# A change to a kernel

A Trainium2 kernel in raw Bass. Each change is traced through the code before it is run; then its result is given, and at the end why.

## The inputs

From the reference program:

~~~python
D_MODEL = 2048
BATCH = 1
SEQ = 256
DEPTH = 1
GRID_W = 64
CTX_LEN = 256
EPS = 1e-6
N_MOD = 6
D_MIX = D_MODEL
D_FOURIER = D_MIX // 2
N_FOURIER_GROUPS = 4
FOURIER_GROUP = D_FOURIER // N_FOURIER_GROUPS
D_SSM = D_MIX - D_FOURIER
SSM_HEAD_DIM = 64
SSM_HEADS = D_SSM // SSM_HEAD_DIM
SSM_GROUPS = 2
SSM_STATE = 128
SSM_CONV = 3
SSM_CHUNK = 128
D_BC = SSM_GROUPS * SSM_STATE
D_XBC = D_SSM + 2 * D_BC
OFF_Z = D_FOURIER
OFF_XBC = OFF_Z + D_SSM
OFF_DT = OFF_XBC + D_XBC
D_IN_PROJ = OFF_DT + 2 * SSM_HEADS
PEER_HEADS = 8
PEER_TOPK = 16
PEER_N_KEYS = 128
PEER_EXPERTS = PEER_N_KEYS * PEER_N_KEYS
PEER_KEY_DIM = 128
PEER_HALF = PEER_KEY_DIM // 2
PEER_TOKEN_BLOCK = 128
kernel_name = 'fourier_ssd_peer_hybrid_dit'
~~~

The reference program's inputs, by name, type and shape:

~~~text
x: float32 [1, 256, 2048]
c: float32 [1, 2048]
ctx: float32 [1, 256, 2048]
c_ctx: float32 [2048]
w_mod: float32 [1, 2048, 12288]
b_mod: float32 [1, 12288]
g_pre_mix: float32 [1, 2048]
g_post_mix: float32 [1, 2048]
g_pre_ffn: float32 [1, 2048]
g_post_ffn: float32 [1, 2048]
w_in: float32 [1, 2048, 3616]
w_fmix: float32 [1, 4, 256, 256]
conv_w: float32 [1, 3, 1536]
conv_b: float32 [1, 1536]
dt_bias_f: float32 [1, 16]
dt_bias_b: float32 [1, 16]
a_log_f: float32 [1, 16]
a_log_b: float32 [1, 16]
d_skip_f: float32 [1, 16]
d_skip_b: float32 [1, 16]
ssm_norm_w: float32 [1, 1024]
w_out: float32 [1, 2048, 2048]
w_query: float32 [1, 2048, 1024]
sub_keys_1: float32 [1, 8, 128, 64]
sub_keys_2: float32 [1, 8, 128, 64]
expert_u: float32 [1, 16384, 2048]
expert_v: float32 [1, 16384, 2048]
~~~

## The kernel

This version passes the check below. Parts that the changes do not touch are left out, as marked.

~~~python
from contextlib import ExitStack
import concourse.bass as bass
from concourse import mybir
F32 = mybir.dt.float32
U32 = mybir.dt.uint32
ALU = mybir.AluOpType
ACT = mybir.ActivationFunctionType
AX = mybir.AxisListType
P = 128
D = 2048
KT = D // P
NQ = 512
# ... lines 13 to 16 left out
GROUPS = 4
# ... lines 18 to 28 left out
TAILS, MORE_TAILS = 4, 8
MASKED = -1e30
LOWEST = -3.0e38
C_C, C_CTX, C_BMOD, C_GPM, C_GQM, C_GPF, C_GQF, C_CW, C_CB, C_NW = 0, 16, 32, 128, 144, 160, 176, 192, 228, 240
NCOL = 248
K_ID, K_ONE, K_TU, K_TL, K_MF, K_MB = range(6)
NCST = 6
KIB = 256
RING = ([("scale", n) for n in range(4)]
        + [("in", OFF_XBC + n * NQ) for n in range(3)]
        + [("in", n * NQ) for n in range(4)]
        + [("out", n * NQ) for n in range(4)]
        + [("query", n * NQ) for n in range(2)])
R_XBC, R_FZ, R_OUT, R_QUERY = 4, 7, 11, 15
AHEAD = 4
SHIFTS = 8
# ... lines 45 to 53 stand in the diff
KEYS_AFTER, PAIRS_AFTER = 1, 5
FIRST_KEYS_AFTER, FIRST_PAIRS_AFTER, FIRST_WEIGHTS_AFTER = 4, 9, 3
LAST_ON_DVE = (8, 10, 12, 14)
LAST_ON_PE = [j for j in range(TOPK) if j not in LAST_ON_DVE]
STATES = [(2, 0), (3, 0), (3, 1), (2, 1), (0, 0), (1, 1)]
def lead(m):
    return LEAD - LEAD_LOSS * m // (UNITS * TOPK)
def u_before(m):
    return TOPK if m == 0 else min(UNITS * TOPK, m + lead(m))
def build(nc, x, ctx_in, w_mod, w_in, w_fmix, w_out, w_query, k1t, k2t, expert_u, expert_v,
          cols_in, rows_in, cst_in, dft_in, iota_in, out):
    with ExitStack() as ctx:
        arena = ctx.enter_context(nc.sbuf_tensor("arena", [P, 207 * KIB], F32))
        PS = ctx.enter_context(nc.psum_tensor("PS", [P, 8, NQ], F32))
        def sem(name):
            return ctx.enter_context(nc.semaphore(name))
        def at(kib, words):
            assert int(kib * KIB) + words <= 207 * KIB
            return arena[:, int(kib * KIB):int(kib * KIB) + words]
# ... lines 73 to 75 left out
        xrow = [at(64 + 8 * t, D) for t in range(2)]
        fmix = at(64, 2048).rearrange("p (g b n) -> p g b n", g=GROUPS, b=2)
        dt_raw, dt_abs, dt, adt, cum, wst, ecum, dec = [at(72 + 0.5 * i, 128) for i in range(8)]
        dtpart = betapart = at(78, 512)
        dtw = at(76, 512).rearrange("p (k h) -> p k h", k=KT)
        hT = at(80, 8192).rearrange("p (s k t) -> p s k t", s=2, k=KT)
        SFA, SFB, SBA, SBB = [at(96 + 4 * i, 1024) for i in range(4)]
        PQ = at(80, 1024).rearrange("p (b n) -> p b n", b=2)
# ... lines 84 to 91 stand in the diff
        xn = [at(162 + 8 * t, D) for t in range(2)]
        xs = at(136, 4096).rearrange("p (t c) -> p t c", t=4)
        brow = at(152, 1024).rearrange("p (t g n) -> p t g n", t=4, g=2)
        BT = at(156, 1024).rearrange("p (g t) -> p g t", g=2)
        CT = at(160, 512).rearrange("p (g t) -> p g t", g=2)
        frow = [at(162 + 4 * t, 1024) for t in range(2)]
        zrow = [at(170 + 4 * t, 1024) for t in range(2)]
        catS = at(162, 2048).rearrange("p (k t) -> p k t", k=8)
# ... lines 100 to 110 left out
        dft = at(178, 1536).rearrange("p (b m n) -> p b m n", b=2, m=3)
# ... lines 112 to 136 left out
        cols = small(NCOL)
# ... lines 138 to 174 left out
        mid_in, late_in = sem("mid_in"), sem("late_in")
# ... lines 176 to 179 left out
        act_order, dve_order, pool_order = sem("act_order"), sem("dve_order"), sem("pool_order")
# ... lines 181 to 189 left out
        tail_used, col_ps = sem("tail_used"), sem("col_ps")
# ... lines 191 to 195 left out
        w_ready, st_ps, st_used, y_ps, y_used, y_init = sem("w_ready"), sem("st_ps"), sem("st_used"), sem("y_ps"), sem("y_used"), sem("y_init")
        o_ps, o_used = sem("o_ps"), sem("o_used")
        pq_ps, pq_evac, at_ps, at_evac, yf_ps, yf_evac = sem("pq_ps"), sem("pq_evac"), sem("at_ps"), sem("at_evac"), sem("yf_ps"), sem("yf_evac")
        yg_ready, gsq_ready, gvar_ready, gstd_ready, yn_ready, yt_ps, yt_evac = [sem(n) for n in (
            "yg_ready", "gsq_ready", "gvar_ready", "gstd_ready", "yn_ready", "yt_ps", "yt_evac")]
        wo_ps, wo_evac = sem("wo_ps"), sem("wo_evac")
        vec_ready, rows_ps, rows_evac = sem("vec_ready"), sem("rows_ps"), sem("rows_evac")
        dram_out, grow_in = sem("dram_out"), sem("grow_in")
        yvar_ready, ystd_ready, x1_ready, xsq_ready, xvar_ready, xstd_ready, h2_ready = [sem(n) for n in (
            "yvar_ready", "ystd_ready", "x1_ready", "xsq_ready", "xvar_ready", "xstd_ready", "h2_ready")]
        h2T_ps, h2T_evac, q_ps, q_evac, keys_zero, sc_ps, sc_evac = [sem(n) for n in (
            "h2T_ps", "h2T_evac", "q_ps", "q_evac", "keys_zero", "sc_ps", "sc_evac")]
# ... lines 208 to 212 left out
        u_used, v_used, coef_ready, pool_go = sem("u_used"), sem("v_used"), sem("coef_ready"), sem("pool_go")
# ... lines 214 to 219 left out
        def chain(eng, order):
            count = [0]
            def step(ins):
                count[0] += 1
                ins.then_inc(order, 1)
                eng.wait_ge(order, count[0])
            return step
        N_SMALL = 4
        @block.sync
        def _(sp):
# ... lines 230 to 254 left out
            for dst, src in ((cols, cols_in), (cst[:, 0:K_TU], cst_in[:, 0:K_TU]), (rowv, rows_in.to_broadcast([P, 128])), (fixed, iota_in)):
# ... lines 256 to 268 left out
                    sp.wait_ge(mod_ps, 4)
                else:
                    sp.wait_ge(xt_ps, 16)
                src = w_mod[2 * P * i:2 * P * (i + 1), 0:D].rearrange("(k p) n -> p k n", p=P)
                sp.dma_start(shift_slot[i % 3], src).then_inc(shift_in[i % 3], 16)
            ring_load(R_XBC + 1)
            sp.wait_ge(xn_ready, 2)
            sp.dma_start(dtw, w_in.rearrange("(k p) n -> p k n", p=P)[:, :, OFF_DT:OFF_DT + 32]).then_inc(mid_in, 16)
# ... lines 277 to 284 stand in the diff
                src = cum_dram[r0:r0 + HEADS, :].rearrange("h l -> (h l)").unsqueeze(0).to_broadcast([P, HEADS * P])
                sp.dma_start(E[d], src).then_inc(decay_in[d], 16)
            def rows_store(stage, r0, r1):
                sp.wait_ge(rows_evac, stage)
                sp.dma_start(rows_dram[r0:r1, :], rowsT[r0:r1, :]).then_inc(dram_out, 16)
                sp.wait_ge(dram_out, 16 * stage + 16)
            def grow_load(v):
                src = rows_dram[KT * v:KT * v + KT, :].rearrange("k p -> (k p)").unsqueeze(0).to_broadcast([P, D])
                sp.dma_start(Grow[v], src).then_inc(grow_in, 16)
            sp.wait_ge(cum_ready, 2)
            sp.dma_start(cum_dram, cumT).then_inc(dram_out, 16)
            ring_load(R_FZ + 1)
            sp.wait_ge(dram_out, 16)
            sp.wait_ge(tail_used, 4 * KT)
            decay_load(0)
            sp.wait_ge(col_ps, 4)
            decay_load(1)
            ring_load(R_FZ + 2)
            ring_load(R_FZ + 3)
# ... lines 304 to 309 stand in the diff
            sp.wait_ge(o_ps, 4)
            grow_load(0)
            grow_load(1)
            sp.wait_ge(pq_ps, GROUPS)
            sp.wait_ge(yg_ready, 2)
            for t in range(2):
                sp.dma_start(xrow[t], x[t * P:(t + 1) * P, :]).then_inc(row_in[t], 16)
            for j in range(R_OUT + 2, R_QUERY):
                ring_load(j)
            rows_store(2, 2 * KT, 3 * KT)
            sp.wait_ge(gsq_ready, 4)
            grow_load(2)
            sp.wait_ge(keys_zero, 1)
            sp.dma_start(keys[0:64, :, 0:NKEYS], k1t).then_inc(keys_in, 16)
            sp.dma_start(keys[64:P, :, NKEYS:2 * NKEYS], k2t).then_inc(keys_in, 16)
            for j in range(R_QUERY, len(RING)):
                ring_load(j)
            rows_store(3, 3 * KT, 4 * KT)
            sp.wait_ge(sc_ps, UNITS)
            grow_load(3)
            for i in range(2 * PARTS):
                t, q = divmod(i, PARTS)
                part = slice(q * D // PARTS, (q + 1) * D // PARTS)
                sp.wait_ge(out_ready, i + 1)
                sp.dma_start(out[t * P:(t + 1) * P, part], xrow[t][:, part]).then_inc(out_done, 16)
            sp.wait_ge(out_done, 2 * PARTS * 16)
        @block.gpsimd
        def _(pool):
            for i in range(2):
# ... lines 339 to 342 left out
            def tail_load(s, half, k, slots=tail_slot):
                src = w_mod[bass.ds(k * P, P), bass.ds(half * 1024 + 4096, 1024)]
                nc.gpsimd.dma_start(slots[s], src).then_inc(tail_in[s], 16)
            pool.wait_ge(shift_ps, SHIFTS)
            for k in range(KT):
                if k >= MORE_TAILS:
                    pool.wait_ge(tail_used, k - MORE_TAILS + 1)
                tail_load(k % MORE_TAILS, 0, k)
            with pool.Fori(1, 4) as half:
                for k in range(KT):
                    pool.wait_ge(tail_used, half * KT + (k - MORE_TAILS + 1))
                    pool.sem_inc(pool_go, 1)
                    tail_load(k % MORE_TAILS, half, k)
            def weigh(n, t, v, d):
                nc.gpsimd.tensor_tensor(heads(wx[n % 2]), heads(xs[:, t, :]), per_head(v, d, t),
                                        ALU.mult).then_inc(w_ready, 1)
            pool.wait_ge(wst_ready, 1)
            pool.wait_ge(row_evac, BBLK)
            pool.wait_ge(tr_ps, BBLK)
# ... lines 362 to 367 stand in the diff
            pool.wait_ge(gt_ps, 1)
            for c in range(2):
                nc.gpsimd.tensor_tensor(heads(yssm[c]), heads(xs[:, c, :]),
# ... lines 371 to 382 stand in the diff
            pool.wait_ge(st_ps, 5)
            weigh(8, 1, dt, 0)
# ... lines 385 to 402 stand in the diff
                nc.gpsimd.indirect_dma_start(slot, None, table, bass.IndirectOffsetOnAxis(ap=idx[:, u % BUF, j:j + 1], axis=0),
                                             ).then_inc(arrived, 16)
            def gather_u(n):
                u, j = divmod(n, TOPK)
                if j == 0:
                    pool.wait_ge(idx_ready, u + 1)
                if n < U_EARLY:
                    if n == EARLY - 1:
# ... lines 411 to 429 left out
            pool.wait_ge(col_ps, 8)
# ... lines 431 to 437 left out
        def _(act):
            step = chain(act, act_order)
            A = nc.scalar.activation
            act.wait_ge(small_in, 16 * N_SMALL)
            A(s2[:, :, 0], cols[:, C_C:C_C + KT], ACT.Silu).then_inc(s2_ready, 1)
            A(s2[:, :, 1], cols[:, C_CTX:C_CTX + KT], ACT.Silu).then_inc(s2_ready, 1)
# ... lines 444 to 494 left out
            for b in range(NBLK + 2):
# ... lines 496 to 501 left out
                if b == DT_AT + 1:
# ... lines 503 to 505 left out
                    step(A(dt_abs, dt_abs, ACT.Exp))
                    step(A(rowv[:, 32:64], rowv[:, 32:64], ACT.Exp))
# ... lines 508 to 518 left out
                    A(cumT, PS[:, 5, 0:P], ACT.Copy).then_inc(cum_ready, 1)
            def fz_out(j):
                t, c = j % 2, (j // 2) % 2
                if j == 0:
                    act.wait_ge(tail_used, 4 * KT)
                act.wait_ge(h_ps, j + 1)
                dst = (frow if j < 4 else zrow)[t][:, c * NQ:(c + 1) * NQ]
                A(dst, PS[:, j % 2, :], ACT.Copy if j < 4 else ACT.Silu).then_inc(h_evac, 1)
            def decay_exp(i):
                act.wait_ge(d_ready, i + 1)
                A(E[i % 2], E[i % 2], ACT.Exp).then_inc(e_ready, 1)
            def rows_copy(bank):
                act.wait_ge(rows_ps, {5: 1, 6: 2, 0: 3}[bank])
                if bank == 6:
                    act.wait_ge(dram_out, 32)
                if bank == 0:
                    act.wait_ge(dram_out, 48)
                A(rowsT, PS[:, bank, 0:P], ACT.Copy).then_inc(rows_evac, 1)
            act.wait_ge(gt_ps, 1)
            A(GT, PS[:, 6, :].rearrange("p (g c l) -> p g c l", g=2, c=2), ACT.Copy).then_inc(gt_evac, 1)
            decay_exp(0)
            fz_out(0)
            act.wait_ge(st_ps, 1)
            A(SFA.rearrange("p (a b) -> p a b", a=2), PS[:, 6:8, :], ACT.Copy).then_inc(st_used, 1)
            fz_out(1)
            decay_exp(1)
            fz_out(2)
            act.wait_ge(st_ps, 3)
            A(SBA.rearrange("p (a b) -> p a b", a=2), PS[:, 6:8, :], ACT.Copy).then_inc(st_used, 1)
# ... lines 548 to 550 left out
            rows_copy(5)
# ... lines 552 to 563 left out
            def yf_out(g):
                act.wait_ge(yf_ps, g + 1)
                A(catF[:, 2 * g:2 * g + 2, :], PS[:, 4, :].rearrange("p (b t) -> p b t", b=2), ACT.Copy).then_inc(yf_evac, 1)
            def y_squares(c):
                act.wait_ge(yg_ready, c + 1)
# ... lines 569 to 580 left out
            def wo_out(n, t):
                act.wait_ge(wo_ps, 2 * n + t + 1)
                ps = PS[:, (n % 2) * 2 + t, :]
                dst = yrow[t][:, n * NQ:(n + 1) * NQ]
                step(A(dst, ps, ACT.Square, accum_out=ysq[:, 4 * t + n:4 * t + n + 1]))
                A(dst, ps, ACT.Copy).then_inc(wo_evac, 1)
            def y_norm(t):
                act.wait_ge(yvar_ready, t + 1)
                A(yss[:, t:t + 1], yss[:, t:t + 1], ACT.Sqrt).then_inc(ystd_ready, 1)
            def x1_norm(t):
                act.wait_ge(x1_ready, t + 1)
                A(yrow[t], xrow[t], ACT.Square, accum_out=xsq[:, t:t + 1]).then_inc(xsq_ready, 1)
# ... lines 593 to 599 stand in the diff
                    if (n, t) == ROWS_AT:
                        rows_copy(6)
                    if (n, t) == (3, 0):
                        y_norm(0)
                        x1_norm(0)
            y_norm(1)
            def h2T_out(t):
                for q in range(4):
                    act.wait_ge(h2T_ps, 4 * t + q + 1)
                    A(h2T[t][:, 4 * q:4 * q + 4, :], PS[:, q, :].rearrange("p (k t) -> p k t", k=4),
                      ACT.Copy).then_inc(h2T_evac, 1)
# ... lines 611 to 619 left out
            h2T_out(0)
            for u in range(UNITS):
                t, h = divmod(u, PH)
                act.wait_ge(q_ps, u + 1)
                A(qT[:, h, t * P:(t + 1) * P], PS[:, 4 + u % 2, 0:P], ACT.Copy).then_inc(q_evac, 1)
                if u != 1:
                    scores_out(max(u - 1, 0))
                if u == 0:
                    x1_norm(1)
                if u == H2T_AT:
                    h2T_out(1)
                if u == LAST_ROWS_AT:
                    rows_copy(0)
                if u == EXP_AT:
                    softmax_exp(0)
            scores_out(UNITS - 1)
            softmax_exp(1)
            def unit(u):
                p = u % BUF
                for g in range(TOPK // GR):
                    act.wait_ge(u_used, u * TOPK + GR * (g + 1))
                    if g == 0:
                        act.wait_ge(gate_ready, u + 1)
                    A(gelu[:, p, GR * g:GR * g + GR], dots[:, p, GR * g:GR * g + GR], ACT.Gelu).then_inc(gelu_ready, 1)
# ... lines 644 to 675 left out
        def _(dve):
            step = chain(dve, dve_order)
            V = nc.vector
            tt, stt, ts = V.tensor_tensor, V.scalar_tensor_tensor, V.tensor_scalar
            step(V.memset(s2pad, 0.0))
            step(V.memset(tails[:, 2 * KT:4 * KT], 0.0))
# ... lines 682 to 684 left out
            ts(rstd, ssq, 1.0 / D, EPS, ALU.mult, ALU.add).then_inc(var_ready, 1)
            dve.wait_ge(std_ready, 1)
            step(V.reciprocal(rstd, rstd))
            for t in range(4):
                if t >= 2:
                    dve.wait_ge(xt_ps, 4 * (t - 1))
                ts(xn[t % 2], (xrow + ctxrow)[t], rstd[:, t:t + 1], None, ALU.mult).then_inc(xn_ready, 1)
            dve.wait_ge(small_in, 16 * N_SMALL)
            def mod_column(v):
                got = PS[:, 6 + v, :].rearrange("p (i j r) -> p j i r", i=4, j=4)
                bm = cols[:, C_BMOD + KT * v:C_BMOD + KT * (v + 1)].rearrange("p (j i) -> p j i", j=4)
                for c in range(2):
                    step(tt(modc[:, KT * v:KT * (v + 1), c].rearrange("p (j i) -> p j i", j=4), got[:, :, :, c], bm, ALU.add))
            dve.wait_ge(modT_ps, 1)
            mod_column(1)
            for s in range(2):
                step(stt(scl[:, s, :], modc[:, KT:2 * KT, s], 1.0, cols[:, C_GPM:C_GPM + KT], ALU.add, ALU.mult))
            dve.wait_ge(ht_evac, 16)
            for k in range(KT):
                for s in range(2):
                    ts(hT[:, s, k, :], hT[:, s, k, :], scl[:, s, k:k + 1], None, ALU.mult).then_inc(ht_mod, 1)
            dve.wait_ge(modT_ps, 2)
            mod_column(0)
            for s in range(2):
                V.tensor_copy(shf[:, s, :], modc[:, 0:KT, s]).then_inc(shf_ready, 1)
                V.tensor_copy(s2pad[:, :, s], modc[:, 0:KT, s]).then_inc(shf_ready, 1)
            def tail_tiles(n0, n1):
                for n in range(n0, n1):
                    half, k = divmod(n, KT)
# ... lines 714 to 725 stand in the diff
                    ins.then_inc(tail_used, 1)
                    dve.wait_ge(tail_used, n + 1)
            def conv(b):
                dve.wait_ge(convin_evac, b + 1)
                if b >= 2:
                    dve.wait_ge(cv_ready, b - 1)
                ns = 2 if b < BBLK else 1
                src, mid = convin[b % 2], convmid[b % 2][:, 0:ns, :]
                w = [cols[:, C_CW + 3 * b + i:C_CW + 3 * b + i + 1] for i in range(3)]
                step(ts(mid, src[:, 0:ns, 1:257], w[1], cols[:, C_CB + b:C_CB + b + 1], ALU.mult, ALU.add))
                step(stt(mid, src[:, 0:ns, 0:256], w[0], mid, ALU.mult, ALU.add))
                stt(mid, src[:, 0:ns, 2:258], w[2], mid, ALU.mult, ALU.add).then_inc(convmid_ready, 1)
            dve.wait_ge(xbc_ps, AHEAD)
            dve.wait_ge(shf_ready, 4)
            for k in range(KT):
                for s in range(2):
                    ts(hT[:, s, k, :], hT[:, s, k, :], shf[:, s, k:k + 1], None, ALU.add).then_inc(ht_shift, 1)
# ... lines 743 to 745 left out
            for b in range(NBLK):
                conv(b)
                if b == DT_AT + 1:
                    dve.wait_ge(dt_ps, 2)
                    bias = rowv[:, 0:32].rearrange("p (d h) -> p d h", d=2).unsqueeze(2).to_broadcast([P, 2, 4, HEADS])
                    step(V.tensor_copy(dth(dt_raw), PS[:, 6, 0:128].rearrange("p (t d h) -> p d t h", t=4, d=2)))
                    for d in range(2):
                        step(tt(dth(dt_raw)[:, d], dth(dt_raw)[:, d], rowv[:, 16 * d:16 * d + 16].unsqueeze(1).to_broadcast([P, 4, HEADS]), ALU.add))
                    stt(dt_abs, dt_raw, -1.0, dt_raw, ALU.mult, ALU.min).then_inc(dtabs_ready, 1)
                    dve.wait_ge(ln_ready, 1)
                    step(stt(dt, dt_raw, 0.0, dt_abs, ALU.max, ALU.add))
                    for d in range(2):
                        ea = rowv[:, 32 + 16 * d:48 + 16 * d].unsqueeze(1).to_broadcast([P, 4, HEADS])
                        stt(dth(adt)[:, d], dth(dt)[:, d], -1.0, ea, ALU.mult, ALU.mult).then_inc(adt_ready, 1)
                if b == DT_AT + 3:
                    dve.wait_ge(cum_ready, 1)
                    tt(wst, PS[:, 6, 128:256], cum, ALU.subtract).then_inc(dif_ready, 1)
                    dve.wait_ge(dec_ready, 3)
                    tt(wst, wst, dt, ALU.mult).then_inc(wst_ready, 1)
                tail_tiles(sum(TAIL_QUOTA[:b]), sum(TAIL_QUOTA[:b + 1]))
            def h3(a):
                return a.rearrange("p (h l) -> p h l", h=HEADS)
            def d_make(i):
# ... lines 769 to 771 left out
                mask = cst[:, K_MF + d, :].unsqueeze(1).to_broadcast([P, HEADS, P])
                step(tt(h3(E[d]), h3(E[d]), cm, ALU.subtract))
                stt(h3(E[d]), h3(E[d]), 0.0, mask, ALU.min, ALU.add).then_inc(d_ready, 1)
            def m_make(i):
                c, d = divmod(i, 2)
                dve.wait_ge(e_ready, i + 1)
                dve.wait_ge(gt_evac, 1)
                e4 = E[d].rearrange("p (g h l) -> p g h l", g=2, h=8)
# ... lines 780 to 788 stand in the diff
                dve.wait_ge(st_used, n + 1)
            def y_add(c):
                dve.wait_ge(y_ps, c + 1)
                dve.wait_ge(y_init, c + 1)
                y2 = yssm[c].rearrange("p (a b) -> p a b", a=2)
                tt(y2, y2, PS[:, 6:8, :], ALU.add).then_inc(y_used, 1)
                dve.wait_ge(y_used, c + 1)
            def o_add(i):
                c, d = divmod(i, 2)
                dve.wait_ge(o_ps, i + 1)
                tt(heads(R[:, 0:1024]), PS[:, 6:8, :].rearrange("p b (h c) -> p (b h) c", c=HD),
                   per_head(ecum, d, c), ALU.mult).then_inc(o_used, 1)
                dve.wait_ge(o_used, i + 1)
                if i == 2:
                    dve.wait_ge(y_init, 2)
                step(tt(yssm[c], yssm[c], R[:, 0:1024], ALU.add))
# ... lines 805 to 812 stand in the diff
                dve.wait_ge(gstd_ready, c + 1)
                step(V.reciprocal(rs, rs))
                for g in range(2):
                    yg = yssm[c][:, g * NQ:(g + 1) * NQ]
                    ts(yg, yg, rs[:, g:g + 1], None, ALU.mult).then_inc(yn_ready, 1)
            dve.wait_ge(mid_in, 32)
            dve.wait_ge(col_ps, 4)
            tt(tailc[:, 0:2, :], PS[:, 7, 256:288].rearrange("p (v k) -> p v k", v=2),
               cols[:, C_BMOD + 32:C_BMOD + 64].rearrange("p (v k) -> p v k", v=2), ALU.add).then_inc(tailc_ready, 1)
            dve.wait_ge(tailc_ready, 1)
            g1, c1, gf = tailc[:, 0, :], tailc[:, 2, :], tailc[:, 3, :]
# ... lines 824 to 847 stand in the diff
                dve.wait_ge(yt_ps, c + 1)
                nw = cols[:, C_NW:C_NW + 8].unsqueeze(2).to_broadcast([P, 8, P])
                src = PS[:, 2 + 4 * c:4 + 4 * c, :].rearrange("p b (k t) -> p (b k) t", t=P)
# ... lines 851 to 861 stand in the diff
            for t in range(2):
                dve.wait_ge(row_in[t], 32)
            def x1_make(t):
                dve.wait_ge(wo_evac, 7 + t)
                r = yss[:, t:t + 1]
                step(V.tensor_reduce(r, ysq[:, 4 * t:4 * t + 4], AX.X, ALU.add))
                ts(r, r, 1.0 / D, EPS, ALU.mult, ALU.add).then_inc(yvar_ready, 1)
                dve.wait_ge(ystd_ready, t + 1)
                dve.wait_ge(grow_in, 32)
                step(V.reciprocal(r, r))
                step(stt(yrow[t], yrow[t], r, Grow[0], ALU.mult, ALU.mult))
                tt(xrow[t], xrow[t], yrow[t], ALU.add).then_inc(x1_ready, 1)
            def x1_variance(t):
                dve.wait_ge(xsq_ready, t + 1)
                ts(xsq[:, t:t + 1], xsq[:, t:t + 1], 1.0 / D, EPS, ALU.mult, ALU.add).then_inc(xvar_ready, 1)
            def h2_make(t):
                q = xsq[:, t:t + 1]
                dve.wait_ge(xstd_ready, t + 1)
                step(V.reciprocal(q, q))
                dve.wait_ge(grow_in, 48)
                step(stt(h2row[t], xrow[t], q, Grow[2], ALU.mult, ALU.mult))
                dve.wait_ge(grow_in, 32)
                tt(h2row[t], h2row[t], Grow[1], ALU.add).then_inc(h2_ready, 1)
            x1_make(0)
            x1_variance(0)
# ... lines 887 to 895 left out
            def pick_keys(u):
# ... lines 897 to 902 left out
                go(tt(c3, v12[:, 0, :].unsqueeze(2).to_broadcast([P, TOPK, TOPK]),
                      v12[:, 1, :].unsqueeze(1).to_broadcast([P, TOPK, TOPK]), ALU.add))
            def pick_pairs(u):
                p, top = u % 2, tops[u % 2]
                top16(top, pos, cand, cand_cut)
                ts(nmax[:, p:p + 1], top[:, 0:1], -1.0, None, ALU.mult).then_inc(nmax_ready, 1)
                go(ts(posh[:, 0, :], pos, 4, None, ALU.logical_shift_right))
                go(ts(posh[:, 1, :], pos, TOPK - 1, None, ALU.bitwise_and))
                for a in range(2):
                    go(tt(onehot, posh[:, a, :].unsqueeze(2).to_broadcast([P, TOPK, TOPK]),
                          iota16.unsqueeze(1).to_broadcast([P, TOPK, TOPK]), ALU.is_equal))
                    go(tt(onehot, onehot, i12f[:, a, :].unsqueeze(1).to_broadcast([P, TOPK, TOPK]), ALU.mult))
                    go(V.tensor_reduce(e12[:, a, :], onehot, AX.X, ALU.add))
                stt(idx[:, u % BUF, :], e12[:, 0, :], float(NKEYS), e12[:, 1, :], ALU.mult, ALU.add).then_inc(idx_ready, 1)
            def weights(u):
# ... lines 918 to 920 left out
                ts(gate[:, u % BUF, :], eexp[p], esum[:, p:p + 1], None, ALU.mult).then_inc(gate_ready, 1)
                dve.wait_ge(gate_ready, u + 1)
            def dot(n):
# ... lines 924 to 931 left out
                V.tensor_tensor_reduce(out=rows, in0=rows, in1=h2row[u // PH], scale=1.0,
                                       scalar=0.0, op0=ALU.mult, op1=ALU.add,
# ... lines 934 to 938 left out
            def last_rows():
                u, p = UNITS - 1, (UNITS - 1) % BUF
                dve.wait_ge(u_used, UNITS * TOPK)
                for j in LAST_ON_DVE:
                    dve.wait_ge(coef_done, u * TOPK + GR * (j // GR + 1))
                    dve.wait_ge(v_in[j % NU], u * (16 * TOPK // NU) + 16 * (j // NU + 1))
                    if j == LAST_ON_DVE[0]:
                        step(ts(last_acc, vslot[j % NU], coef[:, p, j:j + 1], None, ALU.mult))
                    else:
                        step(stt(last_acc, vslot[j % NU], coef[:, p, j:j + 1], last_acc, ALU.mult, ALU.add))
            def last_add(b):
                part = slice(b * NQ, (b + 1) * NQ)
                dve.wait_ge(acc_ps, 3 + b + 1) if b < 3 else dve.wait_ge(v_used, PH * TOPK + (PH - 1) * TOPK + len(LAST_ON_PE))
                tt(last_acc[:, part], last_acc[:, part], PS[:, 4 + b, :], ALU.add).then_inc(acc_added, 1)
            def last_gain(b):
                part = slice(b * NQ, (b + 1) * NQ)
                dve.wait_ge(acc_added, b + 1)
                step(tt(h2row[1][:, part], last_acc[:, part], Grow[3][:, part], ALU.mult))
            def after_block(blk):
# ... lines 958 to 969 left out
                step(V.tensor_reduce(f, fsq[:, 4 * blk:4 * blk + 4], AX.X, ALU.add))
                ts(f, f, 1.0 / D, EPS, ALU.mult, ALU.add).then_inc(xvar_ready, 1)
                dve.wait_ge(xstd_ready, blk + 3)
                step(V.reciprocal(f, f))
                dve.wait_ge(grow_in, 64)
                for q in range(PARTS):
                    part = slice(q * D // PARTS, (q + 1) * D // PARTS)
                    if blk:
                        stt(xrow[1][:, part], h2row[1][:, part], f, xrow[1][:, part], ALU.mult, ALU.add).then_inc(out_ready, 1)
                        continue
# ... lines 980 to 987 stand in the diff
                if n in weights_after:
                    weights(weights_after[n])
                if n in keys_after:
                    pick_keys(keys_after[n])
                if n in pairs_after:
                    pick_pairs(pairs_after[n])
                if n == (PH + 1) * TOPK - 1:
                    after_block(0)
            after_block(1)
        @block.tensor
        def _(pe):
# ... lines 999 to 1078 left out
            def column_sums(half, bank=7, first=256):
                pe.wait_ge(tail_used, KT * (half + 1))
                for j in range(8):
                    n = first + (half % 4) * 8 + j
                    ins = M(PS[:, bank, n:n + 1], tail_acc[half][:, j * P:(j + 1) * P], ones[:, 0:1], start=True, stop=True)
                ins.then_inc(col_ps, 1)
            back = {4: [0], 5: [1, 2], 6: [3, 4]}
            for b in range(NBLK + 2):
                if b < NBLK:
                    xbc(b)
                if b < len(SHIFT_AFTER):
                    for i in range(sum(SHIFT_AFTER[:b]), sum(SHIFT_AFTER[:b + 1])):
# ... lines 1091 to 1119 left out
                if b in (7, 9, 11):
                    column_sums((b - 7) // 2)
# ... lines 1122 to 1129 left out
            def state(n):
# ... lines 1131 to 1140 left out
                ins.then_inc(st_ps, 1)
            def y_inside(c):
# ... lines 1143 to 1149 left out
                ins.then_inc(y_ps, 1)
            def y_state(i):
                c, d = divmod(i, 2)
                st = [SFB, SBA, SFA, SBB][i]
# ... lines 1154 to 1159 left out
            def pq(g):
                if g:
                    pe.wait_ge(pq_evac, g)
                else:
                    pe.wait_ge(late_in, 32)
                    pe.wait_ge(h_evac, 8)
                for b in range(2):
                    for m, k in ((0, 0), (0, 1), (2, 0), (2, 1)):
                        ins = M(PS[:, b, 256 * (m // 2):256 * (m // 2) + 256], dft[:, k, m, b * P:(b + 1) * P],
                                fmix[:, g, k, :], start=(k == 0), stop=(k == 1))
                ins.then_inc(pq_ps, 1)
            def at_make(g):
                if g:
                    pe.wait_ge(at_evac, g)
                for b in range(2):
                    ch = 256 * g + P * b
                    for k in range(2):
                        ins = M(PS[:, 2 + b, :].rearrange("p (m n) -> p m n", m=2), frow[k][:, ch:ch + P], dft[:, k, 0:2, :],
                                start=(k == 0), stop=(k == 1))
                ins.then_inc(at_ps, 1)
# ... lines 1180 to 1187 stand in the diff
                                AT[:, k, 256 * m:256 * m + 256], start=(n == 0), stop=(n == 3))
                ins.then_inc(yf_ps, 1)
            def y_transposes(c):
                pe.wait_ge(yn_ready, 2 * c + 2)
                pe.wait_ge(at_evac, 4) if c == 0 else pe.wait_ge(y_used, 2)
                for k in range(8):
                    ins = nc.tensor.transpose(PS[:, 2 + 4 * c + k // 4, (k % 4) * P:(k % 4 + 1) * P],
                                              yssm[c][:, k * P:(k + 1) * P], ident)
                ins.then_inc(yt_ps, 1)
            def rows_transpose(stage, bank):
                pe.wait_ge(vec_ready, stage)
                nc.tensor.transpose(PS[:, bank, 0:P], tails[:, 0:P], ident).then_inc(rows_ps, 1)
            pe.wait_ge(dec_ready, 3)
            pe.wait_ge(row_evac, BBLK)
            half_chunk(0)
            pe.wait_ge(cv_ready, NBLK)
            pe.wait_ge(cum_ready, 2)
            for g in range(2):
                for c in range(2):
                    ins = M(PS[:, 6, (2 * g + c) * P:(2 * g + c + 1) * P], BT[:, g, c * P:(c + 1) * P],
                            CT[:, g, c * P:(c + 1) * P], start=True, stop=True)
            ins.then_inc(gt_ps, 1)
            column_sums(3)
            state(0)
            half_chunk(1)
            state(1)
            half_chunk(2)
            state(2)
# ... lines 1216 to 1223 stand in the diff
            state(5)
            half_chunk(7)
            pq(0)
            y_state(0)
            at_make(0)
            y_state(1)
            yf_make(0)
            pq(1)
# ... lines 1232 to 1249 left out
            pe.wait_ge(yf_evac, GROUPS)
            for n in range(4):
# ... lines 1252 to 1255 left out
                    w_out(0, 1, 0, 8)
                    y_transposes(1)
                    pe.wait_ge(yt_evac, 2)
                for t in range(2):
                    if n >= 2:
                        pe.wait_ge(wo_evac, 2 * (n - 2) + t + 1)
                    ins = w_out(n, t, 0 if n else 8, KT)
                    ins.then_inc(wo_ps, 1)
# ... lines 1264 to 1273 stand in the diff
                    if t:
                        pe.wait_ge(h2T_evac, q + 1)
                    for i in range(4):
                        k = 4 * q + i
                        ins = nc.tensor.transpose(PS[:, q, i * P:(i + 1) * P], h2row[t][:, k * P:(k + 1) * P], ident)
                    ins.then_inc(h2T_ps, 1)
            def query(u):
                t, h = divmod(u, PH)
# ... lines 1282 to 1285 left out
                for k in range(KT):
                    if h == 0 and k % 4 == 0:
                        pe.wait_ge(h2T_evac, 4 * t + k // 4 + 1)
# ... lines 1289 to 1291 left out
            def key_scores(u):
# ... lines 1293 to 1296 left out
                if u == 0:
                    pe.wait_ge(rows_evac, 2)
                M(PS[:, 6 + u % 2, 0:256], qT[:, h, t * P:(t + 1) * P], keys[:, h, :], start=True, stop=True).then_inc(sc_ps, 1)
            pe.wait_ge(wo_evac, 8)
            h2_transposes(0)
            for u in range(UNITS):
                query(u)
                if u == 0:
                    pe.wait_ge(keys_in, 32)
                if u != 1:
                    key_scores(max(u - 1, 0))
                if u == H2T_AT:
                    h2_transposes(1)
                if u == LAST_ROWS_AT:
                    pe.wait_ge(h2T_evac, 8)
                    rows_transpose(3, 0)
            key_scores(UNITS - 1)
            def expert_rows(m):
                u, j = divmod(m, TOPK)
                blk = u // PH
                pe.wait_ge(v_in[m % NV], 16 * (m // NV + 1))
                pe.wait_ge(coef_ready, u * TOPK + (LAST_ON_PE.index(j) if u == UNITS - 1 else j) + 1)
                if m == 0:
                    pe.wait_ge(rows_evac, 3)
                first, last = m % (PH * TOPK) == 0, m % (PH * TOPK) == PH * TOPK - 1
                for b in range(4):
                    ins = M(PS[:, 4 * blk + b, :], diag_slot[j % 8], vslot[m % NV][:, b * NQ:(b + 1) * NQ], start=first, stop=last)
                    if last and b < 3:
                        ins.then_inc(acc_ps, 1)
                ins.then_inc(v_used, 1)
            for m in range(UNITS * TOPK):
                if not (m // TOPK == UNITS - 1 and m % TOPK in LAST_ON_DVE):
                    expert_rows(m)
def _columns(v):
    import numpy as np
    return np.ascontiguousarray(np.asarray(v).reshape(-1, P).T)
def _layout(i):
# ... lines 1334 to 1342 left out
    dft = waves.reshape(2, P, 3, 256).transpose(1, 0, 2, 3).astype(f)
    conv_w = np.asarray(i["conv_w"][0]).reshape(3, NBLK, P).transpose(2, 1, 0).reshape(P, 3 * NBLK)
    cols = np.concatenate([_columns(i["c"]), _columns(i["c_ctx"]), _columns(i["b_mod"]), _columns(i["g_pre_mix"]),
# ... lines 1346 to 1350 left out
    arrays = [i["x"][0], i["ctx"][0], i["w_mod"][0], i["w_in"][0], i["w_fmix"][0], i["w_out"][0], i["w_query"][0],
              keys[0], keys[1], i["expert_u"][0], i["expert_v"][0], cols, rows, cst, dft,
              np.concatenate([np.broadcast_to(np.arange(TOPK, dtype=f), (P, TOPK)), (n[:, None] % 32 == np.arange(32)).astype(f)], axis=1)]
    return [np.ascontiguousarray(a) for a in arrays]
NAMES = ["x", "ctx", "w_mod", "w_in", "w_fmix", "w_out", "w_query", "k1t", "k2t", "expert_u", "expert_v",
         "cols", "rows", "cst", "dft", "iota"]
# ... lines 1357 to 1368 left out
~~~

## The check

Each version is built for the chip and then run in the instruction-level simulator with its race detector on. The run must end, and the outputs must be finite and agree with the reference within bounds. A version can fail by a data race, a semaphore race, a deadlock, NaN or inf, wrong values, a read of memory that it has not written, or a refusal by the build. The simulator fills memory that was never written with NaN and refuses most reads of bytes that still belong to an earlier tile.

## Change 1, to the kernel above

~~~diff
--- before.py
+++ after.py
@@ -45,9 +45,11 @@
 SHIFT_AFTER = [3, 2, 3]
 PIECES = 4
 DT_AT = AHEAD + 1
+MID_QUOTA = [3, 1, 4, 9, 15]
+LATE_QUOTA = [4, 1, 1, 9, 17]
 TAIL_QUOTA = [2, 3, 5, 7, 7, 7, 7, 6, 6, 6, 5, 3]
 ROWS_AT = (1, 1)
-SUMS_AT = {(1, 0): [4, 5], (2, 0): [6], (3, 0): [7]}
+SUMS_AT = {(0, 0): 6, (1, 0): 7}
 H2T_AT = 4
 LAST_ROWS_AT = 6
 EXP_AT = 3
@@ -84,8 +86,9 @@
         AT = at(84, 1024).rearrange("p (b n) -> p b n", b=2)
         catF = at(88, 2048).rearrange("p (k t) -> p k t", k=8)
         tail_slot = [at(k + 4 * s, 1024) for k in (112, 162) for s in range(TAILS)]
+        tail_mid = [at(k, 1024) for k in (64, 68, 112, 116)]
         tail_late = [at(136 + 4 * s, 1024) for s in range(TAILS)]
-        tail_acc = [at(k, 1024) for k in (128, 132, 128, 132, 152, 132, 128, 132)]
+        tail_acc = [at(k, 1024) for k in (128, 132, 128, 132, 178, 76, 116, 112)]
         R = at(112, 1024)
         E = [at(120 + 8 * d, 2048) for d in range(2)]
         ctxrow = [at(136 + 8 * t, D) for t in range(2)]
@@ -277,8 +280,6 @@
             sp.dma_start(cst[:, K_TU:], cst_in[:, K_TU:]).then_inc(mid_in, 16)
             for j in range(R_XBC + 2, R_FZ + 1):
                 ring_load(j)
-            sp.dma_start(fmix, w_fmix.rearrange("g (b p) n -> p g b n", p=P)).then_inc(late_in, 16)
-            sp.dma_start(dft, dft_in).then_inc(late_in, 16)
             def decay_load(i):
                 c, d = divmod(i, 2)
                 r0 = 64 * d + HEADS * c
@@ -304,6 +305,10 @@
             sp.wait_ge(y_ps, 1)
             decay_load(2)
             decay_load(3)
+            sp.wait_ge(tail_used, 6 * KT)
+            sp.dma_start(fmix, w_fmix.rearrange("g (b p) n -> p g b n", p=P)).then_inc(late_in, 16)
+            sp.wait_ge(col_ps, 5)
+            sp.dma_start(dft, dft_in).then_inc(late_in, 16)
             for j in range(R_OUT, R_OUT + 2):
                 ring_load(j)
             rows_store(1, 0, 2 * KT)
@@ -362,6 +367,11 @@
             pool.wait_ge(cv_ready, NBLK)
             weigh(0, 2, wst, 0)
             weigh(1, 3, wst, 0)
+            def mid_loads(n0, n1):
+                for n in range(n0, n1):
+                    pool.wait_ge(tail_used, 4 * KT if n < TAILS else 4 * KT + n - TAILS + 1)
+                    tail_load(n % TAILS, 4 + n // KT, n % KT, tail_mid)
+            mid_loads(0, 4)
             skip = [rowv[:, 64 + 16 * i:80 + 16 * i] for i in range(2)]
             nc.gpsimd.tensor_tensor(skip[0], skip[0], skip[1], ALU.add).then_inc(pool_order, 1)
             pool.wait_ge(pool_order, 1)
@@ -371,12 +381,16 @@
                                         skip[0].unsqueeze(2).to_broadcast([P, HEADS, HD]), ALU.mult).then_inc(y_init, 1)
             pool.wait_ge(st_ps, 1)
             weigh(2, 3, wst, 1)
+            mid_loads(4, 4 + MID_QUOTA[0])
             pool.wait_ge(st_ps, 2)
             weigh(3, 2, wst, 1)
+            mid_loads(4 + MID_QUOTA[0], 4 + sum(MID_QUOTA[:3]))
             pool.wait_ge(st_ps, 3)
             weigh(4, 0, dt, 0)
+            mid_loads(4 + sum(MID_QUOTA[:3]), 4 + sum(MID_QUOTA[:4]))
             pool.wait_ge(st_ps, 4)
             weigh(5, 0, dt, 1)
+            mid_loads(4 + sum(MID_QUOTA[:4]), 2 * KT)
             pool.wait_ge(y_ps, 1)
             weigh(6, 0, wst, 0)
             weigh(7, 1, wst, 1)
@@ -385,18 +399,9 @@
             pool.wait_ge(st_ps, 6)
             weigh(9, 1, dt, 1)
             pool.wait_ge(w_ready, 10)
-            for k in range(KT):
-                if k >= TAILS:
-                    pool.wait_ge(tail_used, 4 * KT + k - TAILS + 1)
-                tail_load(k % TAILS, 4, k, tail_late)
-            pool.wait_ge(yg_ready, 2)
-            pool.wait_ge(y_ps, 2)
-            with pool.Fori(5, 8) as half:
-                for k in range(KT):
-                    pool.wait_ge(tail_used, half * KT + (k - TAILS + 1))
-                    pool.sem_inc(pool_go, 1)
-                    tail_load(k % TAILS, half, k)
-            pool.wait_ge(col_ps, 5)
+            for n in range(2 * KT):
+                pool.wait_ge(tail_used, 6 * KT if n < TAILS else 6 * KT + n - TAILS + 1)
+                tail_load(n % TAILS, 6 + n // KT, n % KT, tail_late)
             pool.wait_ge(yt_ps, 2)
             nc.gpsimd.memset(keys, 0.0).then_inc(keys_zero, 1)
             def gather(table, slot, arrived, u, j):
@@ -593,7 +598,7 @@
                 act.wait_ge(xvar_ready, t + 1)
                 A(xsq[:, t:t + 1], xsq[:, t:t + 1], ACT.Sqrt).then_inc(xstd_ready, 1)
             act.wait_ge(yt_ps, 2)
-            act.wait_ge(tail_used, 5 * KT)
+            act.wait_ge(tail_used, 8 * KT)
             for n in range(4):
                 for t in range(2):
                     wo_out(n, t)
@@ -714,12 +719,10 @@
                     slot = n % (MORE_TAILS if half < 4 else TAILS)
                     times = n // MORE_TAILS + 1 if half < 4 else 4 * KT // MORE_TAILS + (n - 4 * KT) // TAILS + 1
                     dve.wait_ge(tail_in[slot], 16 * times)
-                    acc, tile = tail_acc[half], (tail_late if half == 4 else tail_slot)[slot]
+                    acc, tile = tail_acc[half], (tail_slot if half < 4 else tail_mid if half < 6 else tail_late)[slot]
                     if k == 0:
-                        if half in (2, 3, 7):
-                            dve.wait_ge(col_ps, {2: 1, 3: 2, 7: 6}[half])
-                        if half == 4:
-                            dve.wait_ge(st_ps, 6)
+                        if half in (2, 3):
+                            dve.wait_ge(col_ps, half - 1)
                         ins = ts(acc, tile, s2[:, k, 0:1], None, ALU.mult)
                     else:
                         ins = stt(acc, tile, s2[:, k, 0:1], acc, ALU.mult, ALU.add)
@@ -780,9 +783,16 @@
                 for g in range(2):
                     gt = GT[:, g, c, :].unsqueeze(1).to_broadcast([P, 8, P])
                     tt(e4[:, g], e4[:, g], gt, ALU.mult).then_inc(m_ready, 1)
-            def st_update(n, new, old):
+            def mid_tiles(i):
+                tail_tiles(4 * KT + sum(MID_QUOTA[:i]), 4 * KT + sum(MID_QUOTA[:i + 1]))
+            def late_tiles(i):
+                tail_tiles(6 * KT + sum(LATE_QUOTA[:i]), 6 * KT + sum(LATE_QUOTA[:i + 1]))
+            def st_decay(n, new, old):
                 t, d = STATES[n]
                 step(tt(heads(new), heads(old), per_head(dec, d, t), ALU.mult))
+            def st_update(n, new, old):
+                if n != 3:
+                    st_decay(n, new, old)
                 dve.wait_ge(st_ps, n + 1)
                 n2 = new.rearrange("p (a b) -> p a b", a=2)
                 tt(n2, n2, PS[:, 6:8, :], ALU.add).then_inc(st_used, 1)
@@ -805,8 +815,6 @@
             def y_gate(c):
                 dve.wait_ge(h_evac, 8)
                 tt(yssm[c], yssm[c], zrow[c], ALU.mult).then_inc(yg_ready, 1)
-                if c:
-                    tail_tiles(64, 80)
                 dve.wait_ge(gsq_ready, 2 * c + 2)
                 rs = grs[:, 2 * c:2 * c + 2]
                 ts(rs, gsq[:, 2 * c:2 * c + 2], 1.0 / NQ, EPS, ALU.mult, ALU.add).then_inc(gvar_ready, 1)
@@ -824,24 +832,37 @@
             tt(g1, g1, cols[:, C_GQM:C_GQM + KT], ALU.mult).then_inc(vec_ready, 1)
             d_make(0)
             m_make(0)
+            mid_tiles(0)
             dve.wait_ge(st_used, 1)
             st_update(1, SFB, SFA)
             d_make(1)
+            mid_tiles(1)
             m_make(1)
+            mid_tiles(2)
             dve.wait_ge(st_used, 3)
+            st_decay(3, SBB, SBA)
+            mid_tiles(3)
             st_update(3, SBB, SBA)
+            mid_tiles(4)
             y_add(0)
             d_make(2)
             st_update(4, SFA, SFB)
             st_update(5, SBA, SBB)
             m_make(2)
+            dve.wait_ge(col_ps, 6)
+            step(tt(c1, PS[:, 4, 0:16], cols[:, C_BMOD + 64:C_BMOD + 80], ALU.add))
+            stt(c1, c1, 1.0, cols[:, C_GPF:C_GPF + KT], ALU.add, ALU.mult).then_inc(vec_ready, 1)
             d_make(3)
             m_make(3)
+            late_tiles(0)
             o_add(0)
             o_add(1)
+            late_tiles(1)
             y_gate(0)
+            late_tiles(2)
             o_add(2)
             o_add(3)
+            late_tiles(3)
             y_add(1)
             y_gate(1)
             def yt_out(c):
@@ -851,11 +872,7 @@
                 tt(catS[:, :, c * P:(c + 1) * P], src, nw, ALU.mult).then_inc(yt_evac, 1)
             yt_out(0)
             yt_out(1)
-            tail_tiles(80, 104)
-            dve.wait_ge(col_ps, 6)
-            step(tt(c1, PS[:, 4, 0:16], cols[:, C_BMOD + 64:C_BMOD + 80], ALU.add))
-            stt(c1, c1, 1.0, cols[:, C_GPF:C_GPF + KT], ALU.add, ALU.mult).then_inc(vec_ready, 1)
-            tail_tiles(104, 128)
+            late_tiles(4)
             dve.wait_ge(col_ps, 8)
             step(tt(gf, PS[:, 4, 16:32], cols[:, C_BMOD + 80:C_BMOD + 96], ALU.add))
             tt(gf, gf, cols[:, C_GQF:C_GQF + KT], ALU.mult).then_inc(vec_ready, 1)
@@ -980,8 +997,8 @@
                     step(stt(h2row[blk][:, part], PS[:, 4 * blk + q, :], f, Grow[3][:, part], ALU.mult, ALU.mult))
                     tt(xrow[blk][:, part], xrow[blk][:, part], h2row[blk][:, part], ALU.add).then_inc(out_ready, 1)
             pick_keys(0)
+            x1_variance(1)
             pick_pairs(0)
-            x1_variance(1)
             h2_make(1)
             for n in range(UNITS * TOPK):
                 dot(n)
@@ -1180,8 +1197,7 @@
             def yf_make(g):
                 pe.wait_ge(at_evac, g + 1)
                 pe.wait_ge(pq_evac, g + 1)
-                if g:
-                    pe.wait_ge(yf_evac, g)
+                pe.wait_ge(yf_evac, g) if g else pe.wait_ge(vec_ready, 2)
                 for b in range(2):
                     for n, (m, k) in enumerate(((0, 0), (0, 1), (1, 0), (1, 1))):
                         ins = M(PS[:, 4, 256 * b:256 * b + 256], PQ[:, k, 256 * m + P * b:256 * m + P * b + P],
@@ -1216,8 +1232,10 @@
             half_chunk(3)
             state(3)
             half_chunk(4)
+            column_sums(4, 4, 0)
             y_inside(0)
             half_chunk(5)
+            column_sums(5, 4, 0)
             rows_transpose(1, 5)
             state(4)
             half_chunk(6)
@@ -1264,10 +1282,7 @@
                     if (n, t) == ROWS_AT:
                         rows_transpose(2, 6)
                     if (n, t) in SUMS_AT:
-                        for half in SUMS_AT[n, t]:
-                            if half == 6:
-                                pe.wait_ge(vec_ready, 2)
-                            column_sums(half, 4, 0)
+                        column_sums(SUMS_AT[n, t], 4, 0)
             def h2_transposes(t):
                 pe.wait_ge(h2_ready, t + 1)
                 for q in range(4):
~~~

### Trace

1. Hunks in order:
- Constants: MID_QUOTA and LATE_QUOTA are added. SUMS_AT moves half 6 to (0,0) and half 7 to (1,0).
- Memory: tail_mid at 64, 68, 112, 116 KiB. tail_acc for halves 4 to 7 becomes 178, 76, 116, 112.
- SP: the fmix and dft loads move behind tail_used 96 and col_ps 5.
- Pool: mid_loads are interleaved with weigh, and late loads go to tail_late. The Fori and its yg_ready, y_ps and col_ps 5 waits go.
- ACT: the wait before wo_out rises to tail_used 8*KT.
- DVE: tile choice and start waits change. st_decay is split off, mid/late tiles are spread out, c1 is made earlier, and x1_variance(1) moves.
- PE: yf_make(0) waits vec_ready 2. column_sums(4) and (5) move before and after y_inside(0), in bank 4. SUMS_AT holds single halves.

2. Counts. MID_QUOTA sums to 3+1+4+9+15=32 and LATE_QUOTA to 4+1+1+9+17=32. DVE mid tiles are 64..66, 67, 68..71, 72..80, 81..95. Late tiles are 96..99, 100, 101, 102..110, 111..127. Every tile is covered once. For n=64, `times` is 8+0+1=9; slots 0..3 each had 8 loads before, so the wait is 144 and the ninth load meets it. For n=95, slot 3, it is 8+7+1=16. For n=127 it is 24. These agree with the loads.

3. Can Pool and DVE lock? Pool loads relative tiles 0..3 at tail_used 64. Tiles 4..6 need at most 67, which mid_tiles(0) gives. Tiles 7..11 follow st_ps 2 and weigh(3) and need at most 72, given by mid_tiles(2), whose tile 7 needs only tail_used 68. Tiles 12..20 follow weigh(4) and need at most 81, given by mid_tiles(3). Tiles 21..31 follow weigh(5) and need at most 92, given by mid_tiles(4). mid_tiles(3) waits for st_used 3, which comes from ACT after st_ps 3; weigh(2) and weigh(3) are already issued. State 3 needs weigh(3), not the later loads. No cycle shows in the printed lines.

4. Does PE block this? column_sums(4) waits tail_used 80, inside mid_tiles(3), after state(3) is issued. column_sums(5) waits 96. mid_tiles(4) precedes `y_add(0)` and needs st_ps 4, already past on PE. SP waits tail_used 96 only after decay_load(2) and (3), so the next E contents are not held back. pq(0) gets late_in 32 from SP, which after those loads needs only tail_used 96 and col_ps 5. This closes.

5. Memory reuse. fmix covers 64..72, where tail_mid[0:2] lie; `sp.wait_ge(tail_used, 6 * KT)` puts it after tile 95. dft covers 178..184; accumulator 4 is 178..182, and `sp.wait_ge(col_ps, 5)` follows its last reader. Accumulator 5 is 76..80, inside xrow[1]; its reload waits pq_ps 4, from PE instructions after column_sums(5), and matmuls complete in program order. The prior readers of dtw and dtpart are in left-out lines, so that start cannot be closed here.

6. R is 112..116, shared with tail_mid[2] and accumulator 7. Tile 95 is consumed before o_add(0). Half 7 starts at n=112, in late_tiles(4), after o_add(3), whose final add uses `step`. Late slots 136..152 lie on xs; Pool's w_ready 10 and its own earlier y_init multiplies precede the loads, and y_add(1), through y_init, is a further reader of yssm, not of xs. No fault is seen there.

7. Bank 4. Half 4 writes columns 0..7 and half 5 writes 8..15. c1 reads 0:16 after col_ps 6, and yf_make(0) waits vec_ready 2, so PE does not collide with the read. Halves 6 and 7 write 16..31 after yf_evac GROUPS. DVE reads 16:32 only after col_ps 8. The query that reuses bank 4 follows h2T_evac, hence h2_ready, hence the DVE read. This matches the bank × quadrant guarding rule in the Trainium skill's "PSUM — Partial Sum Buffer".

8. The tails transposes: rows_transpose reads `tails[:, 0:P]`, all columns, at each stage. The initial `memset(tails[:, 2 * KT:4 * KT], 0.0)` fills the not-yet-made c1 and gf columns, which shows that early stages read them. Can stage 1 race with the new c1 write? PE does column_sums(5), then rows_transpose(1,5), then state(4). col_ps 6 alone would not order the write. But DVE runs st_update(4) first, which waits `st_ps, n + 1` = 5, incremented by state(4) after the transpose. That closes stage 1.

9. Can stage 2 race with the gf write? On PE the new order is: (0,0) w_out, column_sums(6); (0,1) w_out; (1,0) w_out, column_sums(7), making col_ps 8; (1,1) w_out; then rows_transpose(2,6), waiting only for vec_ready 2. On DVE, after late_tiles(4), come `dve.wait_ge(col_ps, 8)` and `step(tt(gf, PS[:, 4, 16:32], ...))`, then the multiply into gf. Nothing in between waits for rows_ps 2, rows_evac 2 or wo_ps. gf is `tailc[:, 3, :]`, columns 48..63 by the memset and by rows_store(3)'s rows 3*KT..4*KT, inside the transpose's 0:128.

10. Was it ordered before? Half 7 used to sit at (3,0), so col_ps 8 came after rows_transpose(2,6) at (1,1), and PE's program order protected the read. The move to (1,0) reverses this. After column_sums(7), DVE can write gf while PE still runs w_out(1,1) and then reads the same bytes. vec_ready 2 was reached long before by c1. Could another wait save it? ACT's tail_used 128 is behind neither access. rows_transpose(3,0) waits vec_ready 3 but concerns the later read. Nothing closes it. The tailc view's declaration is left out, but the memset and the row ranges fix the layout.

11. Remaining: x1_variance(1) before pick_pairs(0) waits xsq_ready 2, from ACT at u==0 after scores_out(0); pick_pairs does not feed it. ACT's tail_used 128 comes from DVE without wo_evac. Both are live.

12. Weighing: the counts, deadlock paths and bank 4 hold. The stage 2 transpose of `tails` and the DVE writes of gf have no ordering on any schedule. Row values sent to DRAM at stage 2 are only 32..47, so numbers could still agree, but the race detector should report the access pair. The expected first failure is a data race on tails columns 48..63.

Verdict before the run: it fails with a data race (chance of passing: 9 in 100).

### Result

The version failed with a data race.

~~~text
RaceCondition: Single-core race (core 0)
READ(arena) without proper synchronization with prior op WRITE(arena) which is DVE instruction #309, but this READ is only synchronized with DVE instructions through #307.
Prior Instruction I-4773 : DVE TensorTensor wait:S[dve_order]>=53 out=[dt.float32@arena_set+48456:[[52992, 128], [1, 16]]] in=[dt.float32@arena_set+48456:[[52992, 128], [1, 16]], dt.float32@arena_set+48176:[[52992, 128], [1, 16]]] op=AluOpType.mult  update:S[vec_ready]++1
Current Instruction I-7473 :  PE Matmult wait:S[vec_ready]>=2 out=[dt.float32@PS_set+3072:[[4096, 128], [1, 128]]] in=[dt.float32@arena_set+47104:[[52992, 128], [1, 128]], dt.float32@arena_set+48408:[[52992, 128], [1, 128]]] start_tensor_calc=True stop_tensor_calc=True is_transpose=True tile_size=(128, 128) tile_position=(0, 0)  update:S[rows_ps]++1
~~~

## Trying a fix

Steps 9 and 10 found this fault. Instruction I-7473 is `rows_transpose(2, 6)`, whose tails read starts at 48408; DVE #309 writes gf at 48456, column 48. This repair orders both gf writes, #308 included, after that read: DVE should await `rows_ps` 2.

~~~diff
--- before.py
+++ after.py
@@ -875,4 +875,5 @@
             late_tiles(4)
             dve.wait_ge(col_ps, 8)
+            dve.wait_ge(rows_ps, 2)
             step(tt(gf, PS[:, 4, 16:32], cols[:, C_BMOD + 80:C_BMOD + 96], ALU.add))
             tt(gf, gf, cols[:, C_GQF:C_GQF + KT], ALU.mult).then_inc(vec_ready, 1)
~~~

The stage 2 transpose itself raises `rows_ps` to 2, so the add and the multiply into gf both follow its read. That transpose needs vec_ready 2, from c1, and earlier w_out work, none of which needs gf, so no cycle appears. Stage 3 still follows vec_ready 3. The remaining risk is a second race hidden by this one, chiefly in the reused accumulator regions whose other users are left out. Chance of passing: 84 in 100.

The patched version passed the check.

The run confirms that `rows_ps` 2 before the gf add closes the race and hides no second one; the patched version was not run on a chip. The patch cures the fault and keeps the whole change. It gives up only the overlap of the gf add and multiply with PE's work up to the stage 2 transpose. Moving `ROWS_AT` to (0, 1), ahead of column_sums(7), is another place to mend; no run tested it.

## Why change 1 failed

The message applies this rule: two engines' accesses to the same bytes, one of them a write, need waits, direct or through other instructions, that order one after the other. It reports the pair although, by the code, the read's result for those bytes is not used. Before the change PE's program order protected these lines: column_sums(7), which gives `col_ps` 8, stood behind the stage 2 transpose.

On a chip the failing version would keep its values, by the code (not run): the contested columns become rows 48..63, stage 2 stored only rows 32..47, and the third transpose, after `vec_ready` 3, rewrote the rest.

The trace in hindsight. The forecast was right. Steps 9 and 10 decided it, the first with the missing wait and the second with the reversed order. Step 12's remark that the numbers could still agree fits the code. Step 5 left the start of accumulator 5 open on left-out lines, and step 10 took the tailc view from the memset and row ranges; the message's addresses settle the second. The patched version passed with accumulator 5 unchanged, so the check found nothing in the first.

To carry over. When work that releases a producer is moved earlier on one engine, list every access on that engine that now stands behind it and touches the bytes the producer writes, even bytes whose value is not used. Check that each is ordered against the write, directly or through other waits: either the access follows the write, or the write follows the access.
